# A change to a kernel

A Trainium2 kernel in Tile. Each change is traced through the code before it is run; then its result is given, and at the end why.

## The inputs

From the reference program:

~~~python
D_MODEL = 1024
BATCH = 1
SEQ = 2048
DEPTH = 2
DEC_BATCH = 8
DEC_SEQ = 1
PAST_LEN = 2048
PAGE_SIZE = 128
N_ATTN_LAYERS = (DEPTH + 1) // 2
N_DELTA_LAYERS = DEPTH // 2
MIX_W = D_MODEL
EPS = 1e-6
POOL_WINDOWS = (2, 4, 8, 16)
POOL_GROUPS = 4
POOL_W = MIX_W // 4
POOL_GC = POOL_W // POOL_GROUPS
POOL_PREFIX = max(POOL_WINDOWS) - 1
DIFF_W = MIX_W - POOL_W
DIFF_DV = 128
DIFF_HEADS = DIFF_W // DIFF_DV
DIFF_DH = DIFF_DV // 2
ROPE_THETA = 10000.0
Q_BLOCK = 128
DELTA_W = (3 * MIX_W) // 4
DELTA_DK = 128
DELTA_DV = 128
DELTA_HEADS = DELTA_W // DELTA_DV
CONV_WIDTH = 4
CONV_CH = 3 * DELTA_W
DELTA_CHUNK = 64
SG_W = MIX_W - DELTA_W
SG_GROUPS = 4
SG_GC = SG_W // SG_GROUPS
SG_CHUNK = 128
IN_E = POOL_W + 3 * DIFF_W + MIX_W
IN_O = CONV_CH + 2 * SG_W + 2 * DELTA_HEADS + MIX_W
kernel_name = 'pool_diffattn_gdn_sgmlp_hybrid_step'
~~~

The reference program's inputs, by name, type and shape:

~~~text
x_prompt: float32 [1, 2048, 1024]
x_sample: float32 [8, 1, 1024]
cache_k: float32 [1, 160, 128, 12, 64]
cache_v: float32 [1, 160, 128, 6, 128]
state_pool: float32 [1, 8, 15, 256]
state_conv: float32 [1, 8, 3, 2304]
state_delta: float32 [1, 8, 6, 128, 128]
page_table: int32 [8, 16]
norm_w: float32 [2, 1024]
w_in_e: float32 [1, 1024, 3584]
w_out_e: float32 [1, 1024, 1024]
pool_w: float32 [1, 4, 64, 64]
pool_scale: float32 [1, 256]
qn_w: float32 [1, 64]
kn_w: float32 [1, 64]
lam_qk: float32 [1, 4, 64]
subln_w: float32 [1, 128]
w_in_o: float32 [1, 1024, 3852]
w_out_o: float32 [1, 1024, 1024]
conv_w: float32 [1, 4, 2304]
a_log: float32 [1, 6]
dt_bias: float32 [1, 6]
onorm_w: float32 [1, 128]
vnorm_w: float32 [1, 4, 64]
w_s: float32 [1, 4, 128, 128]
b_s: float32 [1, 4, 128]
~~~

## The kernel

This version passes the check below. Parts that the changes do not touch are left out, as marked.

~~~python
import math
from contextlib import ExitStack, nullcontext
import numpy as np
import concourse.bass as bass
import concourse.tile as tile
from concourse import mybir
from concourse.bass import ds
from concourse.masks import make_identity
F32 = mybir.dt.float32
F32R = mybir.dt.float32r
BF16 = mybir.dt.bfloat16
I32 = mybir.dt.int32
AF = mybir.ActivationFunctionType
ALU = mybir.AluOpType
AX = mybir.AxisListType
PSUM = bass.MemoryType.PSUM
DRAM = bass.MemoryType.DRAM
P = 128
D = 1024
NT = 2048
NS = 8
NH = 6
EPS = 1e-6
NEG = -1.0e30
LAM0 = 0.8 - 0.6 * math.exp(0.0)
HALF = 1024
PAST = 2048
PAGE = 128
KT = 8
SUB = ((0, 384), (384, 384), (768, 256))
QSUB = ((0, 512), (512, 256), (768, 256))
CSUB = ((0, 342), (342, 342), (684, 340))
HW = 4 + HALF + NS
T0, T1, T2 = 4, 6, 6
VA, VB, CB = 2, 5, 14
VS, SA = "P", 2
TS = 12
PC = 1
P3 = (4, 5, 6, 7, 0, 1, 2, 3, 8, 9, 10, 11, 12, 13, 14, 15)
T5 = 4
BO, BR, BU = 2, 2, 4
DORD = (("out", 6), ("step", 5), ("merge16", 3), ("merge", 3), ("front", 1), ("blocks", 1), ("load", 0))
SP = 0
AT = dict(sc="XXDA", tr="Y", pv="B", ot="C")
W1, W2, WA, WB, WC = "P", "D", "P", "PD", "PD"
DE = "PDPPPPP"
CM = 1
BQ, QB, GB, AB = 1, 5, 1, 4
PRIO = dict(delta=1000)
OD = dict(acc="XXD", fr="C", dm="Y", rr="A", do="B", oo="B", side="C", gv0="XXD", gv1="XXD")
PB, TB = 9, 6
W0 = 4, 4, 2
WT = 0
SG, SQ, SV = 1, (1, 1, 1, 1), 3
JOBS = ("q01 q2 g0 k0 g1 p s k1 k2 g2 v0 g3 v1 g4 m v2 g5 g67".split(),
        "v01 q0 q1 g0 q2 g1 k0 g2 p s k1 g3 k2 g4 m v2 g5 g67".split())
class Net:
    def __init__(self, tc, I, O, stop=99):
        self.tc, self.nc, self.I, self.O, self.stop = tc, tc.nc, I, O, stop
        self.root = ExitStack()
        self.const = self.pool(self.root, "const", 1)
        self.sides, self.pace, self.nturn = {}, PC, 0
        self.dram = self.pool(self.root, "dram", 1, DRAM)
        self.ps, self.nbank = self.pool(self.root, "ps", 1, PSUM), {}
    def pool(self, st, name, bufs, space=None, side=None):
        kw = {} if space == DRAM else dict(reuse_waits="tile")
        if space is not None:
            kw["space"] = space
        if side is not None:
            kw["side"] = side
        return st.enter_context(self.tc.tile_pool(name=name, bufs=bufs, **kw))
    def bank(self, kind, *shape):
        tags = self.banks[kind]
        i = self.nbank.get(kind, 0)
        self.nbank[kind] = i + 1
        tag = tags[i % len(tags)]
        t = self.ps.tile([P, 512], F32, tag=tag, name=kind, bufs={"X": 2, "Y": 2}.get(tag, 1))
        n = int(np.prod(shape))
        return t[:, :n] if len(shape) == 1 else t[:, :n].rearrange(
            "p (a b) -> p a b" if len(shape) == 2 else "p (a b c) -> p a b c", **dict(zip("bc", shape[1:])))
    def constants(self):
        nc, I, c = self.nc, self.I, self.const
        self.ident = c.tile([P, P], F32, name="ident")
        make_identity(nc, self.ident)
        self.identb = c.tile([P, P], BF16, name="identb")
        make_identity(nc, self.identb)
        self.ones = c.tile([P, P], F32, name="ones")
        nc.gpsimd.memset(self.ones, 1.0)
        self.mhalf = c.tile([P, 1], F32, name="mhalf")
        nc.gpsimd.memset(self.mhalf, -0.5)
        self.eps = c.tile([P, 1], F32, name="eps")
        nc.gpsimd.memset(self.eps, EPS)
        self.ln2 = c.tile([P, 1], F32, name="ln2")
# ... lines 94 to 96 left out
    def act_set(self, i):
        nc = self.nc
        nc.scalar.add_instruction(mybir.InstLoadActFuncSet(
            name=nc.get_next_instruction_name(), act_func_set_id=i, ins=[], outs=[]))
    def rstd(self, ms, eps=EPS):
        if self.logs and eps == EPS:
            n = ms.shape[0]
            self.nc.scalar.activation(ms, ms, AF.Ln, bias=self.eps[:n])
            self.nc.scalar.activation(ms, ms, AF.Exp, scale=-0.5)
            return
        g = self.nc.gpsimd
        if eps:
            g.tensor_scalar(ms, ms, eps, None, ALU.add)
        g.tensor_tensor(ms, ms, self.mhalf[:ms.shape[0]].broadcast_to(list(ms.shape)), ALU.pow)
    def h_tile(self, src, layer, dst, n, pool, jpool, x=None, keep=None):
        nc = self.nc
        h = pool.tile([P, 4 + HALF], F32, tag="hx", name="hx")[:, :D]
        junk = h
        if x is None:
            x = h
            nc.sync.dma_start(x[:n], src)
            junk = jpool.tile([P, D], BF16, tag="hj", name="hj", bufs=1)
        ss = pool.tile([P, 1], F32, tag="hss", name="hss")
# ... lines 120 to 131 left out
    def split(self, hi, lo, src):
        self.nc.scalar.copy(hi, src)
        self.nc.vector.tensor_tensor(lo, src, hi.bitcast(F32), ALU.subtract)
    def w_unit(self, src, width):
        nc = self.nc
        n = 4 * width if width > P else 1024
        hi = self.wp.tile([P, n], F32R, tag="whi", name="whi", bufs=self.wbufs[0])
        lo = self.wp.tile([P, n], F32R, tag="wlo", name="wlo", bufs=self.wbufs[1])
        raw = self.wp.tile([P, n], F32, tag="wraw", name="wraw", bufs=self.wbufs[2])
        nc.sync.dma_start(raw, src)
        nc.scalar.copy(hi, raw)
        e = (nc.gpsimd, nc.vector)["PD".index(self.wsplit[self.turn() % len(self.wsplit)])]
        e.tensor_tensor(lo, raw, hi.bitcast(F32), ALU.subtract)
        r = lambda t: t.rearrange("p (k c) -> p k c", c=width)
        return r(hi), r(lo)
    def stream(self, srcs, ahead=2):
        q, srcs = [], list(srcs)
        def more():
            if srcs:
                q.append(self.w_unit(*srcs.pop(0)))
        for _ in range(ahead):
            more()
        def nxt():
            more()
            return q.pop(0)
        return nxt
    def mm3(self, out, ah, al, bh, bl, first, last):
        mm = self.nc.tensor.matmul
        mm(out, ah, bh, start=first, stop=False)
        mm(out, ah, bl, start=False, stop=False)
        mm(out, al, bh, start=False, stop=last)
    def tm_block(self, out, tok, units):
        for k in range(KT):
            wh, wl = units[k // 4]
            self.mm3(out, tok[0][:, k, :], tok[1][:, k, :], wh[:, k % 4, :], wl[:, k % 4, :],
                     k == 0, k == KT - 1)
    def fm_block(self, out, unit, tok):
        wh, wl = unit
        for k in range(KT):
            self.mm3(out, wh[:, k, :], wl[:, k, :], tok[0][:, k, :], tok[1][:, k, :],
                     k == 0, k == KT - 1)
    def big_pair(self, s, n):
        tag = "s" if n == 256 else "b"
        bufs = self.bigs[tag]
        w = 264 if n == 256 else n
        return [self.big.tile([P, KT, w], F32R, tag=tag + e, name=tag + e, bufs=bufs) for e in "hl"]
    def h_subs(self, half, ns, sub=QSUB):
        subs = []
        for s, (t0, n) in enumerate(sub):
            hi, lo = self.big_pair(s, n)
            m = ns if s == 2 else 0
            subs.append((hi[:, :, :n + m], lo[:, :, :n + m], half * HALF + t0, n, m))
        return subs
    def h_half(self, half, layer, src, src_s, pool, jpool, sub=SUB):
        subs = self.h_subs(half, NS if src_s is not None else 0, sub)
        for t in range(8):
            r0 = half * HALF + t * P
            self.h_tile(src[r0:r0 + P, :], layer, self.tok_tile(subs, t), P, pool, jpool)
            self.tick(self.pace)
        if src_s is not None:
            hi, lo = subs[2][:2]
            self.h_tile(src_s, layer, (hi[:, :, 256:], lo[:, :, 256:]), NS, pool, jpool)
        return subs
    def tok_tile(self, subs, t):
        for hi, lo, t0, n, ns in subs:
            o = t * P - t0 % HALF
            if 0 <= o < n:
                return hi[:, :, o:o + P], lo[:, :, o:o + P]
    def rope_tables(self):
        nc, I = self.nc, self.I
        self.qkw = self.c0.tile([P, 2, 2, 64], F32, name="qkw")
        for j, nm in enumerate(("qn_w", "kn_w")):
            w = I[nm]
            nc.sync.dma_start(self.qkw[:, j, 0, :], w.broadcast_to([P, 64]))
            for o in (0, 32):
                nc.gpsimd.tensor_copy(self.qkw[:, j, 1, o:o + 32], self.qkw[:, j, 0, 32 - o:64 - o])
        nc.gpsimd.tensor_scalar(self.qkw[:, 0], self.qkw[:, 0], 0.125, None, ALU.mult)
    def rope_half(self, pool, half, j):
        nc, I = self.nc, self.I
        t = pool.tile([P, 8, 2, 64], F32, tag="rope", name="rope", bufs=1)
        nc.sync.dma_start(t, I["rope"][half * HALF:(half + 1) * HALF].rearrange("(t p) s d -> p t s d", p=P))
        for s in range(2):
            nc.gpsimd.tensor_tensor(t[:, :, s, :], t[:, :, s, :],
                                    self.qkw[:, j, s:s + 1, :].broadcast_to([P, 8, 64]), ALU.mult)
        return t
    def qk_norm_rope(self, pool, ps, C, S, np_, nt, ng):
# ... lines 218 to 221 left out
        sq = pool.tile([P, n, 64], F32, tag="qsq", name="qsq")[:np_]
        nc.scalar.activation(sq, flat, AF.Square, scale=0.125)
        ss = pool.tile([P, n], F32, tag="qss", name="qss")[:np_]
        nc.vector.tensor_reduce(ss, sq, AX.X, ALU.add)
        a = pool.tile([P, n, 64], F32, tag="qxn", name="qxn")[:np_]
        a4 = a.rearrange("p (t g) d -> p t g d", t=nt)
        nc.vector.tensor_tensor(a4, x4, C[:, :, None, :].broadcast_to([np_, nt, ng, 64]), ALU.mult)
        b = pool.tile([P, n, 64], F32, tag="qb", name="qb")[:np_]
# ... lines 230 to 234 left out
        r = pool.tile([P, n, 64], F32, tag="qr", name="qr", bufs=3)[:np_]
# ... lines 236 to 239 left out
    def in_even(self):
        self.t5 = 5
        self.wbufs, self.wsplit = W0, WA
        self.banks = dict(acc="XXDAB", tr="Y", h="Y", side="C")
        nc, I, O = self.nc, self.I, self.O
        st = ExitStack()
# ... lines 246 to 249 left out
        nw0 = self.pool(st, "nw0", 1).tile([P, D], F32, name="nw0")
# ... lines 251 to 257 left out
        f = lambda nm, sh, dt=F32: dr.tile(sh, dt, name=nm)
# ... lines 259 to 264 left out
        W = I["w_in_e"]
        for half in range(2):
# ... lines 267 to 273 left out
            for j in JOBS[half]:
                if j[0] in "qkv":
                    kind = "qkv".index(j[0])
                    if kind < 2 and j[1] == "0":
                        rope = self.rope_half(qk, half, kind)
                        if half == 0:
                            srope = qk.tile([NS, 1, 2, 64], F32, tag="srope", name="srope")
# ... lines 281 to 306 left out
    def gate0(self, g, unit, sub, bank, pool):
        hi, lo, t0, n, ns = sub
        ps = self.bank(bank, 512)
        self.fm_block(ps[:, :n + ns], unit, (hi, lo))
        self.silu2_store(pool, ps, self.sg, g * P, t0, n, ns)
    def qkv_block(self, half, kind, cb, tp, subs, units, rope, wk):
# ... lines 313 to 320 left out
        if kind == 2:
            v = wk.tile([P, 2, 256], F32, tag="qr", name="vf", bufs=3)
# ... lines 323 to 327 left out
        if kind == 1:
            nc.sync.dma_start(rows(O["new_k_prompt"]), r)
        pt = self.bank("tr", 2, 2, P)
        for hh in range(2):
            for i in range(2):
                nc.tensor.transpose(pt[:, hh, i, :], r[:, i, hh * P:hh * P + P], self.ident)
        hi = wk.tile([P, 2, 2, P], F32R, tag="vh", name="qhi")
        lo = wk.tile([P, 2, 2, P], F32R, tag="vl", name="qlo")
# ... lines 336 to 340 left out
    def qkv_sample(self, kind, cb, sub, units, srope, wk):
# ... lines 342 to 344 left out
        if kind == 2:
            r = wk.tile([P, 1, 256], F32, tag="qr", name="sv", bufs=3)[:NS]
# ... lines 347 to 371 left out
    def pool_in(self, half, subs, nxt, wk):
        nc, I, O = self.nc, self.I, self.O
        if half == 0:
            pw = self.c0
            self.pw = pw.tile([P, 2, P], F32, name="pw")
# ... lines 377 to 380 left out
            self.psc = pw.tile([P, 2], F32, name="psc")
            nc.sync.dma_start(self.psc, I["pool_scale"][0].rearrange("(t p) -> p t", p=P), allow_slow_non_contiguous=True)
            nc.vector.tensor_scalar(self.psc, self.psc, 0.5, None, ALU.mult)
            self.icnt = pw.tile([P, 2, 16], F32, name="icnt")
            nc.sync.dma_start(self.icnt, I["icnt"])
            self.iw = pw.tile([P, 2], F32, name="iw")
            nc.sync.dma_start(self.iw, I["iw"])
            self.uhalo = pw.tile([P, 2, 16], F32, name="uhalo")
            nc.gpsimd.memset(self.uhalo, 0.0)
            self.us = pw.tile([P, 2, NS * 16], F32, name="us")
# ... lines 391 to 393 left out
        for g in range(2):
            unit = nxt()
            u = wk.tile([P, 16 + HALF], F32, tag="u", name="u", bufs=2)
# ... lines 397 to 412 left out
    def pool_sums(self, half, utiles, wk, hp):
        nc = self.nc
        for g in range(2):
            u = utiles[g]
            w1, w2 = (2, 4) if g == 0 else (8, 16)
            s = hp.tile([P, 16 + HALF], F32, tag="hx", name="us")
            L = 16 + HALF
            nc.gpsimd.tensor_tensor(s[:, 1:], u[:, 1:], u[:, :L - 1], ALU.add)
            cur, sh = s, 2
            while sh < w2:
                if sh == w1:
                    nx = hp.tile([P, 16 + HALF], F32, tag="hx", name="us")
                    nc.gpsimd.tensor_tensor(nx[64:, 2 * sh - 1:], cur[64:, 2 * sh - 1:], cur[64:, sh - 1:L - sh], ALU.add)
                    nc.gpsimd.tensor_copy(nx[:64, 16:], cur[:64, 16:])
                else:
                    nx = hp.tile([P, 16 + HALF], F32, tag="hx", name="us")
                    nc.gpsimd.tensor_tensor(nx[:, 2 * sh - 1:], cur[:, 2 * sh - 1:], cur[:, sh - 1:L - sh], ALU.add)
                cur, sh = nx, sh * 2
            if half == 0:
                d16 = wk.tile([P, 16], F32, tag="d16", name="d16")
                nc.vector.tensor_tensor(d16, cur[:, 16:32], self.icnt[:, g, :], ALU.mult)
                nc.vector.tensor_tensor(d16, d16, u[:, 16:32], ALU.subtract)
            nc.vector.scalar_tensor_tensor(u[:, 16:], cur[:, 16:], self.iw[:, g:g + 1], u[:, 16:], ALU.mult, ALU.subtract)
            if half == 0:
                nc.vector.tensor_copy(u[:, 16:32], d16)
    def pool_mix(self, half, utiles, wk):
# ... lines 439 to 441 left out
        for g in range(2):
# ... lines 443 to 449 left out
            if half == 0:
                sd = wk.tile([P, NS], F32, tag="sd", name="sd")
                for hf, w in enumerate((w1, w2)):
                    pp = slice(hf * 64, hf * 64 + 64)
                    nc.vector.tensor_reduce(sd[pp], us[pp, g, :, 16 - w:16], AX.X, ALU.add)
                nc.vector.scalar_tensor_tensor(sd, sd, self.iw[:, g:g + 1], us[:, g, :, 15], ALU.mult, ALU.subtract)
                ps = acc()
                nc.tensor.matmul(ps[:, :NS], self.pw[:, g, :], sd, start=True, stop=True)
                a = wk.tile([P, NS], F32, tag="sa", name="sa")
# ... lines 459 to 461 left out
    NJ = PAST // PAGE
    def page(self, pool, cache, b, j):
        nc = self.nc
        t = pool.tile([P, 768], F32, tag="kp", name="kp", bufs=3)
        i = b * self.NJ + j
        with self.tc.issue_after(self.mark):
            r = nc.sync.value_load(self.tab[0:1, i:i + 1], min_val=0, max_val=cache.shape[1] - 1)
        nc.sync.dma_start(t, cache[0, ds(r, 1)].rearrange("o p h d -> (o p) (h d)"))
        return t
    def store(self, dst, src):
        self.mark = self.nc.sync.dma_start(dst, src).ins
    def sample_scores(self, pool):
        nc, I, NJ = self.nc, self.I, self.NJ
        one = lambda sh, nm: pool.tile(sh, F32, name=nm, bufs=1)
        sc = one([P, NS, NJ, 12], "sc")
        for b in range(NS):
            qb = pool.tile([P, 768], F32, tag="qb", name="qb", bufs=1)
            nc.sync.dma_start(qb, self.svec[0, b:b + 1, :].broadcast_to([P, 768]))
            for j in range(NJ):
                k = self.page(pool, I["cache_k"], b, j)
                (nc.vector if j % 3 == 2 else nc.gpsimd).tensor_tensor(k, k, qb, ALU.mult)
                nc.vector.tensor_reduce(sc[:, b, j, :], k.rearrange("p (h d) -> p h d", d=64), AX.X, ALU.add)
                yield
        qn, kn = (pool.tile([P, 768], F32, tag="kp", name="qkn", bufs=3)[:NS] for _ in range(2))
# ... lines 486 to 490 left out
        sd = self.dram.tile([NS, 12], F32, name="snew")
# ... lines 492 to 494 left out
        mp = one([P, NS, 12], "mp")
        nc.vector.tensor_reduce(mp, sc.rearrange("p b j h -> p b h j"), AX.X, ALU.max)
        mpf = mp.rearrange("p b h -> p (b h)")
        pt = self.bank("side", P)
# ... lines 499 to 507 left out
        for b in range(NS):
            nc.vector.tensor_tensor(sc[:, b], sc[:, b], mp[:, b:b + 1, :].broadcast_to([P, NJ, 12]), ALU.subtract)
        nc.scalar.activation(sc, sc, AF.Exp)
        nc.vector.tensor_tensor(sn, sn, mp, ALU.subtract)
        nc.scalar.activation(sn, sn, AF.Exp)
        ls = one([P, NS, 12], "ls")
        nc.vector.tensor_reduce(ls, sc.rearrange("p b j h -> p b h j"), AX.X, ALU.add)
        pl = self.bank("side", P)
        nc.tensor.matmul(pl[:, :96], self.ones, ls.rearrange("p b h -> p (b h)"), start=True, stop=True)
        nc.vector.tensor_tensor(ls.rearrange("p b h -> p (b h)"), pl[:, :96], sn.rearrange("p b h -> p (b h)"), ALU.add)
        nc.vector.reciprocal(ls, ls)
        l2 = ls.rearrange("p b (h c) -> p b h c", c=2)
        nc.vector.tensor_scalar(l2[:, :, :, 1], l2[:, :, :, 1], self.nlam, None, ALU.mult)
        yield
        tmp = one([P, NJ, NH], "atmp")
        for b in range(NS):
            s4 = sc[:, b].rearrange("p j (h c) -> p j h c", c=2)
            cb = lambda c: l2[:, b:b + 1, :, c].broadcast_to([P, NJ, NH])
            nc.vector.tensor_tensor(self.at[:, b], s4[:, :, :, 0], cb(0), ALU.mult)
# ... lines 527 to 533 left out
        ad = self.dram.tile([NS, NH], F32, name="anew")
        nc.sync.dma_start(ad.rearrange("b h -> (b h)")[None, :], an[0:1].rearrange("p b h -> p (b h)"))
        nc.sync.dma_start(self.an8, ad)
    def sample_values(self):
        nc, I, NJ = self.nc, self.I, self.NJ
        od = self.dram.tile([NS, 768], F32, name="osamp")
        h3 = lambda a: a.rearrange("p (h d) -> p h d", d=P)
        for b in range(NS):
            acc = self.sv.tile([P, 768], F32, tag="sacc", name="sacc", bufs=1)
# ... lines 543 to 559 left out
            row = self.sv.tile([P, 768], F32, tag="kp", name="srow", bufs=3)[0:1]
# ... lines 561 to 566 left out
        o, v = (self.sv.tile([P, 768], F32, tag="kp", name="so", bufs=3)[:NS] for _ in range(2))
# ... lines 568 to 573 left out
        ss = self.sv.tile([NS, NH], F32, name="sss", bufs=1)
# ... lines 575 to 580 left out
        of = self.sv.tile([P, NH, NS], F32, name="sof", bufs=1)
        nc.vector.tensor_scalar(of, pt, self.sub_w, None, ALU.mult)
        nc.sync.dma_start(self.cat[256:, NT:].rearrange("(h p) t -> p h t", p=P), of)
    def sample_out(self, pool, hp):
        nc, I = self.nc, self.I
        x = hp.tile([P, 4 + HALF], F32, tag="hx", name="smx")[:NS, :D]
        nc.sync.dma_start(x, I["x_sample"][:, 0, :])
        cg = hp.tile([P, 4 + HALF], F32, tag="hx", name="smcg")[:, :2 * KT * NS]
# ... lines 589 to 591 left out
        hi, lo = (pool.tile([P, KT, NS], F32R, name=nm, bufs=1) for nm in ("smh", "sml"))
        nc.vector.tensor_tensor(c, c, g, ALU.mult)
        nc.vector.tensor_copy(hi, c)
        nc.vector.tensor_tensor(lo, c, hi.bitcast(F32), ALU.subtract)
        for cb in range(4):
            cs = slice(cb * 256, cb * 256 + 256)
# ... lines 598 to 605 left out
        self.nw[1] = hp.tile([P, 4 + HALF], F32, tag="hx", name="nw1")[:, :D]
        nc.sync.dma_start(self.nw[1][:NS], I["norm_w"][1:2, :].broadcast_to([NS, D]))
        self.hs = pool.tile([P, KT, NS], F32, name="hs", bufs=1)
        self.h_tile(None, 1, None, NS, hp, pool, x, self.hs)
    def tick(self, n=1, kind="delta"):
        g, p = self.sides.get(kind), PRIO.get(kind, 0)
        for _ in range(n):
            if g is None:
                break
            with self.tc.high_priority(p) if p else nullcontext():
                if next(g, 0) == 0:
                    g = self.sides[kind] = None
    def lam_const(self):
        nc, I, c = self.nc, self.I, self.const
        tmp = ExitStack()
        t = self.pool(tmp, "lam", 1)
        lq = t.tile([P, 4, 64], F32, name="lq")
        nc.sync.dma_start(lq, I["lam_qk"].rearrange("a c d -> a (c d)").broadcast_to([P, 256]))
        pr = t.tile([P, 2, 64], F32, name="lpr")
        for i in range(2):
            nc.vector.tensor_tensor(pr[:, i], lq[:, 2 * i], lq[:, 2 * i + 1], ALU.mult)
        e = c.tile([P, 2], F32, name="lexp")
        nc.vector.tensor_reduce(e, pr, AX.X, ALU.add)
        nc.scalar.activation(e, e, AF.Exp)
        self.nlam = c.tile([P, 1], F32, name="nlam")
        nc.vector.scalar_tensor_tensor(self.nlam, e[:, 1:2], -LAM0, e[:, 0:1], ALU.add, ALU.subtract)
        tmp.close()
        self.sub_w = c.tile([P, 1], F32, name="subw")
        nc.sync.dma_start(self.sub_w, I["subln_w"].rearrange("a d -> d a"), allow_slow_non_contiguous=True)
        nc.vector.tensor_scalar(self.sub_w, self.sub_w, 0.5 * (1.0 - LAM0), None, ALU.mult)
        self.at = c.tile([P, NS, self.NJ, NH], F32, name="at")
        self.an8 = c.tile([NS, NH], F32, name="an8")
        self.tab = c.tile([1, NS * self.NJ], I32, name="tab")
        nc.sync.dma_start(self.tab, I["page_table"].rearrange("b j -> (b j)")[None, :])
        self.maskb = c.tile([P, P], BF16, name="maskb")
        nc.gpsimd.memset(self.maskb, 0.0)
        nc.gpsimd.affine_select(self.maskb, self.maskb, pattern=[[-1, P]], compare_op=ALU.is_ge, fill=NEG, base=0,
                                channel_multiplier=1)
    def attention(self):
        st = ExitStack()
        nc, I = self.nc, self.I
        self.banks = AT
        kv = self.pool(st, "kv", 5)
        qp = self.pool(st, "qp", 3)
        sm = self.pool(st, "sm", 4)
        tp = self.pool(st, "tp", TB)
        pp = self.pool(st, "pp", PB)
        done = None
        for h in range(NH):
            kvt, qt = [], {}
            rev = h == NH - 1
            for j in range(4):
                cs = slice(j * 512, j * 512 + 512)
                kh = kv.tile([P, 2, 512], F32R, tag="kh", name="kh")
                kl = kv.tile([P, 2, 512], F32R, tag="kl", name="kl")
                v = kv.tile([P, 4, P], F32, tag="v", name="v")
                for s, t in ((0, kh), (1, kl)):
                    src = self.ks[h][s][:, cs].rearrange("(c d) t -> d c t", c=2)
                    for o in (0, 64):
                        nc.sync.dma_start(t[o:o + 64].bitcast(F32), src)
                j = 3 - j if rev else j
                qt[j] = q = qp.tile([P, 2, 512], F32R, tag="q", name="q")
                for s in range(2):
                    for c in range(2):
                        o = 64 * (c ^ s)
                        nc.sync.dma_start(q[o:o + 64, c, :].bitcast(F32), self.qs[h][s][64 * c:64 * c + 64, j * 512:j * 512 + 512])
                nc.sync.dma_start(v, self.vs[cs, h * P:h * P + P].rearrange("(t p) d -> p t d", p=P))
                kvt.append((kh, kl, v))
            if h == 2:
                self.sides["w_out"] = self.w_out(I["w_out_e"], [[self.wop.tile([P, KT, w], F32R, name=f"wo{c0}{e}") for e in "hl"]
                                          for c0, w in QSUB],
                           lambda: sm.tile([P, 1024], F32, tag="wr", name="wr", bufs=1), W1)
            for n, i in enumerate(reversed(range(16)) if rev else range(16)):
                self.tick(1, "w_out")
                if n % 4 == 0:
                    ss = sm.tile([P, 4], F32, tag="ss", name="ss", bufs=2)
                    ob = sm.tile([P, 4, P], F32, tag="ob", name="ob", bufs=2)
                self.attn_tile(i, kvt, qt[i // 4], ob[:, i % 4, :], ss[:, i % 4:i % 4 + 1], pp, tp, sm)
                if done:
                    self.attn_out(*done, sm)
                    done = None
                if n % 4 == 3:
                    self.rstd(ss)
                    nc.gpsimd.tensor_tensor(ob, ob, ss[:, :, None].broadcast_to([P, 4, P]), ALU.mult)
                    done = h, i // 4, ob
        self.attn_out(*done, sm)
        st.close()
    def attn_out(self, h, quad, ob, sm):
        nc = self.nc
        pt = self.bank("ot", 4, P)
        for t in range(4):
            nc.tensor.transpose(pt[:, t, :], ob[:, t, :], self.ident)
        o = sm.tile([P, 4, P], F32, tag="o", name="o", bufs=2)
        nc.scalar.mul(o, pt, self.sub_w)
        self.store(self.cat[256 + h * P:256 + h * P + P, quad * 512:quad * 512 + 512],
                   o.rearrange("p t c -> p (t c)"))
    def attn_tile(self, i, kvt, qt, o, oss, pp, tp, sm):
        nc = self.nc
        mm = nc.tensor.matmul
        nk = i + 1
        nch = (nk + 3) // 4
        q0 = (i % 4) * P
        nb = sm.tile([P, 2, 4], F32, tag="nb", name="nb")
        l = sm.tile([P, 2, 4], F32, tag="l", name="l")
        pc = []
        with self.tc.high_priority(SP) if SP else nullcontext():
            for j in range(nch):
# ... lines 713 to 715 left out
                p = pp.tile([P, 2, 512], F32, tag="p", name="p")
                for c in range(2):
                    sc = self.bank("sc", 512)
                    qc = qt[:, c, q0:q0 + P]
                    last = j == nch - 1
                    mm(sc[:, :w], qc, kh[:, c, :w], start=True, stop=False)
                    mm(sc[:, :w], qc, kl[:, c, :w], start=False, stop=not last)
                    if last:
                        mm(sc[:, n - P:n], self.identb, self.maskb, start=False, stop=True)
                    nc.vector.tensor_reduce(nb[:, c, j:j + 1], sc[:, :n], AX.X, ALU.max, negate=True)
                    nc.scalar.activation(p[:, c, :n], sc[:, :n], AF.Exp, bias=nb[:, c, j:j + 1],
                                         accum_out=l[:, c, j:j + 1])
                pc.append((p, n))
        cf = sm.tile([P, 2, 4], F32, tag="cf", name="cf")
        f = cf[:, :, :nch]
        if nch == 1:
            nc.vector.reciprocal(f, l[:, :, :1])
            nc.vector.tensor_scalar(f[:, 1, :], f[:, 1, :], self.nlam, None, ALU.mult)
        else:
            r = sm.tile([P, 2], F32, tag="r", name="r")
            m = sm.tile([P, 2], F32, tag="m", name="m")
            nc.vector.tensor_reduce(m, nb[:, :, :nch], AX.X, ALU.min)
            nc.vector.tensor_tensor(f, m[:, :, None].broadcast_to([P, 2, nch]), nb[:, :, :nch], ALU.subtract)
            nc.scalar.activation(f, f, AF.Exp)
            lf = l[:, :, :nch]
            nc.vector.tensor_tensor(lf, lf, f, ALU.mult)
            nc.vector.tensor_reduce(r, lf, AX.X, ALU.add)
            nc.vector.reciprocal(r, r)
            nc.vector.tensor_scalar(r[:, 1:2], r[:, 1:2], self.nlam, None, ALU.mult)
            nc.vector.tensor_tensor(f, f, r[:, :, None].broadcast_to([P, 2, nch]), ALU.mult)
        pv = self.bank("pv", P)
        for j in range(nch):
            p, n = pc[j]
            nc.gpsimd.tensor_tensor(p[:, 1, :n], p[:, 1, :n], cf[:, 1, j:j + 1].broadcast_to([P, n]), ALU.mult)
            turn = self.turn()
            if turn % 4 < 3:
                nc.vector.scalar_tensor_tensor(p[:, 0, :n], p[:, 0, :n], cf[:, 0, j:j + 1], p[:, 1, :n], ALU.mult, ALU.add)
            else:
                nc.gpsimd.tensor_tensor(p[:, 0, :n], p[:, 0, :n], cf[:, 0, j:j + 1].broadcast_to([P, n]), ALU.mult)
                nc.gpsimd.tensor_tensor(p[:, 0, :n], p[:, 0, :n], p[:, 1, :n], ALU.add)
            pt = self.bank("tr", 4, P)
            nt = n // P
            for t in range(nt):
                nc.tensor.transpose(pt[:, t, :], p[:, 0, t * P:t * P + P], self.ident)
            tt = tp.tile([P, 4, P], F32, tag="pt", name="pt")
            nc.scalar.copy(tt[:, :nt, :], pt[:, :nt, :])
            for t in range(nt):
                mm(pv, tt[:, t, :], kvt[j][2][:, t, :], start=j == 0 and t == 0, stop=j * 4 + t == nk - 1)
        nc.vector.tensor_copy(o, pv)
        junk = sm.tile([P, P], F32, tag="junk", name="junk", bufs=2)
        nc.scalar.activation(junk, pv, AF.Square, scale=P ** -0.5, accum_out=oss)
    def turn(self):
        self.nturn += 1
        return self.nturn
    def w_out(self, src, tiles, get, how):
        nc = self.nc
        self.wout = [(hi, lo, w) for (hi, lo), (_, w) in zip(tiles, QSUB)]
        for (hi, lo), (c0, w) in zip(tiles, QSUB):
            for k in range(0, KT, 2):
                h, l = hi[:, k:k + 2, :w], lo[:, k:k + 2, :w]
                raw = get()[:, :2 * w].rearrange("p (k c) -> p k c", c=w)
                with self.tc.issue_after(self.mark):
                    nc.sync.dma_start(raw, src[k * P:k * P + 256, c0:c0 + w].rearrange("(k p) c -> p k c", p=P))
                nc.scalar.copy(h, raw)
                e = (nc.gpsimd, nc.vector)["PD".index(how[k // 2 % len(how)])]
                e.tensor_tensor(l, raw, h.bitcast(F32), ALU.subtract)
                yield
    def out_tile(self, t0, n, cat, sg, get, x_src, dst, grps=(0, 1)):
# ... lines 784 to 793 left out
        for i, (c, g) in enumerate(cg):
            ks = slice(i * 4, i * 4 + 4)
            nc.gpsimd.tensor_tensor(c, c, g, ALU.mult)
            nc.scalar.copy(hi[:, ks], c)
            nc.vector.tensor_tensor(lo[:, ks], c, hi[:, ks].bitcast(F32), ALU.subtract)
        for i in grps:
            ps = self.bank("acc", 512)
# ... lines 801 to 809 left out
    def out_even(self):
        nc, I = self.nc, self.I
        st = ExitStack()
        self.t5 = T5
        self.banks = dict(acc="XXDA", h="Y", side="C")
        self.wp = self.pool(self.oddst, "wp", 2)
        self.wbufs = 2, 2, 1
        self.hp = hp = self.pool(self.oddst, "hp", 3)
        big = self.pool(self.oddst, "big", 1)
        self.hh, self.hl = (big.tile([P, KT, HW], F32R, name=nm) for nm in ("bh", "bl"))
# ... lines 820 to 822 left out
        self.x1 = self.dram.tile([NT + NS, D], F32, name="x1")
        self.hb = self.dram.tile([8, P, D], F32, name="hb")
        self.nw[1] = self.pool(st, "nw1", 1, side="right").tile([P, D], F32, name="nw1")
        nc.sync.dma_start(self.nw[1], I["norm_w"][1:2, :].broadcast_to([P, D]))
        get = lambda nm: (self.wp.tile([P, D], F32R, tag=nm, name=nm, bufs=2) if nm[0] == "w"
                          else wk.tile([P, D], F32, tag=nm, name=nm) if nm == "ox"
                          else wk.tile([P, 512], F32, tag=nm, name=nm, bufs=4))
        self.sides["values"] = self.sample_values()
        self.subs = self.odd_subs(0, 0)
        for n, t in enumerate(P3):
# ... lines 833 to 837 left out
            else:
                keep = hp.tile([P, 4 + HALF], F32, tag="hx", name="hk")[:, :D]
# ... lines 840 to 843 left out
    def odd_subs(self, half, ns):
        return [(*(a[:, :, 4 + t0:4 + t0 + n + (ns if t0 == 768 else 0)] for a in (self.hh, self.hl)),
                 half * HALF + t0, n, ns if t0 == 768 else 0) for t0, n in QSUB]
    def odd_consts(self, st):
        nc, I = self.nc, self.I
        c = self.pool(st, "oc", 1)
        t = lambda nm, sh, dt=F32: c.tile(sh, dt, name=nm)
# ... lines 851 to 898 left out
    def gelu2(self, pool, ps, p, w, out=None):
        nc = self.nc
        a = self.t512(pool, "ga")[:p, :w]
        out = a if out is None else out
        nc.scalar.activation(a, ps, AF.Square)
        nc.vector.tensor_scalar(a, a, 0.044715, 1.0, ALU.mult, ALU.add)
        nc.vector.tensor_tensor(a, a, ps, ALU.mult)
        nc.scalar.activation(a, a, AF.Tanh, scale=math.sqrt(2.0 / math.pi))
        nc.vector.scalar_tensor_tensor(out, a, 1.0, ps, ALU.add, ALU.mult)
        return out
    def gated_v(self, half, subs, wk, hp):
        nc = self.nc
        units = [self.nxt(), self.nxt()]
        ba = wk.tile([P, 8, 12], F32, tag="ba", name="ba")
        ss = wk.tile([P, 8, 4], F32, tag="vss", name="vss", bufs=1)
        g4 = lambda a: a.rearrange("p (t g c) -> p t g c", g=4, c=64)
        vvs = [hp.tile([P, 4 + HALF], F32, tag="hx", name="vv")[:, :D] for _ in range(2)]
        for t in range(8 + half):
# ... lines 917 to 924 left out
            s = ss[:, t, :] if t < 8 else wk.tile([NS, 4], F32, tag="vs8", name="vs8", bufs=1)
# ... lines 926 to 942 left out
    def beta_logg(self, pool, ba, p, n):
        nc = self.nc
        f = lambda nm: pool.tile([P, n, NH], F32, tag=nm, name=nm, bufs=2 if nm[0] == "b" else 1)[:p]
# ... lines 946 to 955 left out
    def odd(self):
        nc, I, O = self.nc, self.I, self.O
        st = ExitStack()
        self.banks = dict(OD, h=OD["acc"])
        self.odd_consts(st)
        wk = self.pool(st, "wk", 2)
        hp = self.hp
        dr = self.dram
        self.sg1 = dr.tile([D, NT + NS], F32, name="sg1")
        self.cat1 = dr.tile([D, NT + NS], F32, name="cat1")
        self.vd = dr.tile([NT, 256], F32, name="vd")
        self.y1 = dr.tile([2304, NT], F32, name="y1")
        W = I["w_in_o"]
# ... lines 969 to 1015 left out
        self.sides["w_out"] = self.w_out(I["w_out_o"], tiles, lambda: hp.tile([P, 4 + HALF], F32, tag="hx", name="wraw"), W2)
        def get(nm):
            if nm in ("whi", "wlo"):
                return self.wp.tile([P, D], F32R, tag=nm, name=nm, bufs=2)
            if nm[0] == "m":
                return self.t512(wk, nm)
            return hp.tile([P, 4 + HALF], F32, tag="hx", name=nm)[:, :D]
        def out(t, *grps):
            n, t0 = (P, t * P) if t < 16 else (NS, NT)
            dst = O["y_prompt"][t0:t0 + n] if t < 16 else O["y_sample"]
            self.out_tile(t0, n, self.cat1, self.sg1, get, self.x1[t0:t0 + n], dst, grps)
# ... lines 1027 to 1040 left out
    def load_half(self, hp, wk):
# ... lines 1042 to 1045 left out
        for t in range(8):
            raw = hp.tile([P, 4 + HALF], F32, tag="hx", name="hk")[:, :D]
# ... lines 1048 to 1050 left out
            nc.scalar.copy(hi, raw)
            (nc.gpsimd if t % 3 == 2 else nc.vector).tensor_tensor(lo, raw, hi.bitcast(F32), ALU.subtract)
        hi, lo = (a[:, :, 256:] for a in subs[2][:2])
        nc.vector.tensor_copy(hi, self.hs)
        nc.vector.tensor_tensor(lo, self.hs, hi.bitcast(F32), ALU.subtract)
        return subs
    def spatial(self, half, subs, wk, hp):
        nc, nxt = self.nc, self.nxt
        vvs = []
        for i in range(2):
            v = hp.tile([P, 4 + HALF], F32, tag="hx", name="vv")[:, :D].rearrange("p (t c) -> p t c", c=256)
# ... lines 1062 to 1089 left out
    def gate_block(self, wk, g, unit, sub):
        hi, lo, t0, n, ns = sub
        ps = self.bank("acc", 512)
        self.fm_block(ps[:, :n + ns], unit, (hi, lo))
        self.silu2_store(wk, ps, self.sg1, g * P, t0, n, ns)
        self.tick(self.pace)
# ... lines 1096 to 1120 left out
    def t512(self, pool, name):
        return pool.tile([P, 512], F32, tag="t512", name=name, bufs=self.t5)
    def decay(self, half, ba, wk):
        nc = self.nc
        beta, logg = self.beta_logg(wk, ba, P, 8)
        f = lambda nm: wk.tile([P, 8, NH], F32, tag=nm, name=nm)
# ... lines 1127 to 1134 left out
        nc.tensor.matmul(pl[:, :48], self.ones, lf, start=True, stop=True)
        nc.vector.tensor_tensor(kd.rearrange("p t h -> p (t h)"), pl[:, :48], G.rearrange("p t h -> p (t h)"), ALU.subtract)
        nc.scalar.activation(kd, kd, AF.Exp)
        pt = self.bank("side", P)
        nc.tensor.transpose(pt[:48, :], G.rearrange("p t h -> p (t h)"), self.ident)
        gr = wk.tile([48, P], F32, tag="gr", name="gr", bufs=1)
        nc.scalar.copy(gr, pt[:48, :])
        gd = self.dram.tile([8, NH, P], F32, name=f"grow{half}")
        nc.sync.dma_start(gd.rearrange("t h i -> (t h) i"), gr)
        return beta, nG, kd, gd
    def delta(self, half, gt, dl):
        pairs = [dict(half=half, t=t) for t in range(8)]
        items = [dict(half=half, t=t, g=g, pair=pairs[t]) for t in range(8) for g in range(2)]
        stages = dict(load=self.delta_load, front=self.delta_front, blocks=self.delta_blocks, merge16=self.delta_merge16,
                      merge=self.delta_merge, step=self.delta_step, out=self.delta_out)
        for i in range(len(items) + 6):
# ... lines 1151 to 1158 left out
    def de(self, i):
        return self.nc.vector if DE[i] == "D" else self.nc.gpsimd
    def d3(self, dl, nm, bufs, shape=(3, P)):
        return dl.tile([P, *shape], F32, tag=nm, name=nm, bufs=bufs)
# ... lines 1163 to 1175 left out
    def delta_front(self, x, gt, dl):
# ... lines 1177 to 1181 left out
        if g == 0:
            y["gs"] = []
            y["N"] = self.d3(dl, "N", 2, (6, P))
            y["ss"], y["qe"] = (dl.tile([P, 6], F32, tag=nm, name=nm, bufs=3) for nm in ("kss", "qe"))
# ... lines 1186 to 1188 left out
        A = self.d3(dl, "A", AB)
# ... lines 1190 to 1193 left out
        el = dl.tile([P, 3], F32, tag="el", name="el", bufs=5)
# ... lines 1195 to 1208 left out
        hi, lo = (dl.tile([P, 3, 2, P], F32R, tag=nm, name=nm, bufs=b) for nm, b in (("qh", 1), ("cm", CM)))
        nc.scalar.copy(hi, qk)
        self.de(6).tensor_tensor(lo, qk, hi.bitcast(F32), ALU.subtract)
        f = lambda a: a.rearrange("p a b -> p (a b)")
        for o, n in ((0, 2), (2, 1)):
# ... lines 1214 to 1221 left out
    def delta_blocks(self, y, gt, dl):
        nc = self.nc
        B = 16
        nb = P // B
        n = NH * nb
        nm = f"{y['half']}{y['t']}"
        N, ss, qe = y["N"], y["ss"], y["qe"]
        s, c = (dl.tile([P, NH], F32, tag=nm, name=nm, bufs=3) for nm in ("ks", "kc"))
# ... lines 1230 to 1236 left out
        w = lambda name, sh, bufs: dl.tile(sh, F32, tag=name, name=name, bufs=bufs)
        cp = w("ncp", [P, NH, B], 1)
        m = self.d3(dl, "cm", CM, (NH, P))
        self.de(3).tensor_tensor(m.rearrange("p h (b c) -> p h b c", c=B), N.rearrange("p h (b c) -> p h b c", c=B),
                                 self.bmask[:, None].broadcast_to([P, NH, nb, B]), ALU.mult)
        nc.vector.tensor_reduce(cp, m.rearrange("p h (b c) -> p h c b", c=B), AX.X, ALU.add)
        dn = self.dram.tile([NH, P, B], F32, name=f"dn{nm}")
# ... lines 1244 to 1251 left out
        for i in range(B - 1, 0, -1):
            r = B - i
            tv = tmp[:, :i, :r]
            nc.vector.tensor_tensor(tv, nn[:, :i, i:i + 1].broadcast_to([n, i, r]),
                                    U0[:, i:i + 1, i:].broadcast_to([n, i, r]), ALU.mult)
            nc.vector.tensor_tensor(U0[:, :i, i:], U0[:, :i, i:], tv, ALU.subtract)
        nc.vector.tensor_copy(u[:, 1], U0.rearrange("p a b -> p b a"))
        ud = self.dram.tile([2, NH, P, B], F32, name=f"ud{nm}")
# ... lines 1260 to 1263 left out
    def delta_merge16(self, y, gt, dl):
        nc = self.nc
        mm = nc.tensor.matmul
        B = 16
# ... lines 1268 to 1270 left out
        for x in y["gs"]:
            hs = slice(x["g"] * 3, x["g"] * 3 + 3)
            U, T = self.d3(dl, "U", BU), self.d3(dl, "T", 2)
# ... lines 1274 to 1285 left out
        for x in y["gs"]:
# ... lines 1287 to 1289 left out
            for o in (0, 32, 64):
                J = slice(o, o + 32)
# ... lines 1292 to 1295 left out
            for o in (0, 32, 64):
                J = slice(o, o + 32)
                nc.vector.tensor_tensor(T[J, :, J], T[J, :, J], pt[J], ALU.subtract)
            nc.vector.tensor_tensor(U, U, pu, ALU.subtract)
    def delta_merge(self, y, gt, dl):
        nc = self.nc
# ... lines 1302 to 1310 left out
        for x in y["gs"]:
# ... lines 1312 to 1317 left out
            J, L = pairs[0]
# ... lines 1319 to 1322 left out
            J, L = pairs[0]
            nc.scalar.mul(T[L, :, J], pu[L], -1.0)
        H = P // 2
# ... lines 1326 to 1336 left out
    def delta_step(self, x, gt, dl):
        nc = self.nc
        mm = nc.tensor.matmul
        k, q, kt, A, U = (x[n] for n in ("k", "q", "kt", "A", "U"))
        g, c0 = x["g"], x["c0"]
        S = self.S[g]
# ... lines 1343 to 1354 left out
        r = self.d3(dl, "re", BR)
        nc.vector.tensor_tensor(r, vt, p1, ALU.subtract)
        p2 = self.bank("rr", 3, P)
        for i in range(3):
# ... lines 1359 to 1369 left out
        o, ss = self.d3(dl, "o", BO), dl.tile([P, 3], F32, tag="oss", name="oss", bufs=2)
# ... lines 1371 to 1376 left out
    def delta_out(self, x, gt, dl):
        nc = self.nc
        pt = self.bank("oo", 3, P)
        for i in range(3):
            nc.tensor.transpose(pt[:, i, :], x["o"][:, i, :], self.ident)
        o, g, c0 = self.d3(dl, "o", BO), x["g"], x["c0"]
        nc.scalar.mul(o, pt, self.onw)
        nc.sync.dma_start(self.cat1[g * 384:g * 384 + 384, c0:c0 + P].rearrange("(h p) t -> p h t", p=P), o)
    def sample_delta(self, wk, hp):
        nc, I, O = self.nc, self.I, self.O
# ... lines 1387 to 1389 left out
        arena = hp.tile([P, 4 + HALF], F32, tag="hx", name="arena")
        used = [0]
        def f(nm, sh):
            n = int(np.prod(sh[1:]))
            a = arena[:sh[0], used[0]:used[0] + n]
            used[0] += n
            return a if len(sh) == 2 else a.rearrange("p (a b) -> p a b", b=sh[2])
# ... lines 1397 to 1418 left out
        bd = self.dram.tile([2, NH, NS], F32, name="sbgd")
# ... lines 1420 to 1433 left out
        def load(b):
            s = hp.tile([P, 4 + HALF], F32, tag="hx", name="s0")[:, :768].rearrange("p (h v) -> p h v", v=P)
            nc.sync.dma_start(s, sd[0, b].rearrange("h k v -> k h v"))
            return s
# ... lines 1438 to 1446 left out
        nc.vector.tensor_tensor(dlt, po[:, :, 0], bb[:, 1, :], ALU.mult)
        nc.vector.scalar_tensor_tensor(dlt, v, 0.5, dlt, ALU.mult, ALU.subtract)
        nc.vector.tensor_tensor(dlt, dlt, bb[:, 0, :], ALU.mult)
        nc.vector.tensor_tensor(o, po[:, :, 1], bb[:, 1, :], ALU.mult)
# ... lines 1451 to 1457 left out
        dd = self.dram.tile([NH, NS, P], F32, name="sdd")
        nc.sync.dma_start(dd.rearrange("h b v -> (h b) v"), dr)
        def load2(b, g):
            s = hp.tile([P, 4 + HALF], F32, tag="hx", name="s1")[:, :768].rearrange("p (h v) -> p h v", v=P)
            nc.sync.dma_start(s[:, :3], sd[0, b, g:g + 3].rearrange("h k v -> k h v"))
            nc.sync.dma_start(s[:, 3:], dd[g:g + 3, b:b + 1, :].rearrange("h o v -> o h v").broadcast_to([P, 3, P]))
            return s[:, :3], s[:, 3:], b, g
# ... lines 1465 to 1483 left out
    def sample_sg(self, wk):
        nc, I, O = self.nc, self.I, self.O
        nc.sync.dma_start(O["new_sg_v_sample"], self.vv_s)
        w0 = wk.tile([NS, 2, 4], F32, tag="w0", name="w0", bufs=1)
        nc.sync.dma_start(w0[:, 0, :], I["w_st"][:, 0, 0:1].rearrange("g o -> o g").broadcast_to([NS, 4]), allow_slow_non_contiguous=True)
        nc.sync.dma_start(w0[:, 1, :], I["b_s"][0, :, 0:1].rearrange("g o -> o g").broadcast_to([NS, 4]), allow_slow_non_contiguous=True)
        m = wk.tile([NS, 4, 64], F32, tag="sgm", name="sgm", bufs=1)
# ... lines 1491 to 1497 left out
        d = wk.tile([P, 2, NS], F32, tag="sgd", name="sgd", bufs=1)
        nc.vector.scalar_tensor_tensor(d, pt, 0.25, self.us_s, ALU.mult, ALU.mult)
        nc.sync.dma_start(self.cat1[768:, NT:].rearrange("(g p) b -> p g b", p=P), d)
    def run(self):
        self.constants()
        self.in_even()
        wst, self.oddst, self.svst = ExitStack(), ExitStack(), ExitStack()
        self.sv = self.pool(self.svst, "sv", 1, side="right")
        self.wop = self.pool(wst, "wo", 1, side="right")
        if self.stop > 1:
            self.attention()
        if self.stop > 2:
            self.out_even()
        wst.close()
        if self.stop > 3:
            self.odd()
        self.oddst.close()
        self.root.close()
OUTS = {
# ... lines 1517 to 1524 left out
def prepare(inputs):
    A = {k: np.ascontiguousarray(v) for k, v in inputs.items()}
# ... lines 1527 to 1551 left out
    d["w_st"] = np.ascontiguousarray(A["w_s"][0].transpose(0, 2, 1))
    sc = np.pad(A["state_conv"][0], ((0, 0), (0, 1), (0, 0)))
    d["state_conv_t"] = np.ascontiguousarray(sc.transpose(2, 0, 1)).reshape(2304, NS * 4)
    j, i = np.arange(P)[:, None], np.arange(P)[None, :]
    d["lmask"] = ((j // 32 == i // 32) & (j // 16 % 2 == 0) & (i // 16 % 2 == 1)).astype(np.float32)
# ... lines 1557 to 1568 left out
_ORDER = ("y_prompt", "y_sample", "new_k_prompt", "new_v_prompt", "new_k_sample", "new_v_sample", "new_pool_prompt",
          "new_pool_sample", "new_conv_prompt", "new_conv_sample", "new_delta_prompt", "new_delta_sample",
          "new_sg_v_sample")
def kernel(**inputs):
# ... lines 1573 to 1576 left out
    I = {k: nc.dram_tensor(f"in_{k}", a.shape, mybir.dt.from_np(a.dtype), kind="ExternalInput").ap()
         for k, a in arrays.items()}
    O = {k: nc.dram_tensor(f"out_{k}", s, F32, kind="ExternalOutput").ap() for k, s in OUTS.items()}
# ... lines 1580 to 1598 left out
~~~

## The check

Each version is built for the chip and then run in the instruction-level simulator with its race detector on. The run must end, and the outputs must be finite and agree with the reference within bounds. A version can fail by a data race, a semaphore race, a deadlock, NaN or inf, wrong values, a read of memory that it has not written, or a refusal by the build. The simulator fills memory that was never written with NaN and refuses most reads of bytes that still belong to an earlier tile. Tile gives a tile its slot at its first write; tiles of one tag take their slots in the order in which the code first writes them, while other ready work may be reordered; a deadlock over slots is found when the kernel is built. The race detector takes semaphore waits and drains, with what follows from them, as order. Queue order serves between TensorE's matmuls and transposes, except in the row-tile case below; on another engine it does not order a compute instruction's write after an earlier compute instruction's read, whatever the distance. It also counts as data races, when nothing orders them, two engines on one PSUM bank and 32-partition quadrant, reads included; two matmuls from different row tiles of one tiling mode into one bank and quadrant; and two Pool instructions in which different Q7 cores both read or both write the same 16 partitions, the cores being counted from each operand's start partition. A wait on an engine's compute instruction covers its earlier compute instructions. Most reads of SBUF or PSUM bytes last written under another tensor's name are refused, padding included.

## Change 1, to the kernel above

~~~diff
--- before.py
+++ after.py
@@ -41,7 +41,7 @@
 BO, BR, BU = 2, 2, 4
 DORD = (("out", 6), ("step", 5), ("merge16", 3), ("merge", 3), ("front", 1), ("blocks", 1), ("load", 0))
 SP = 0
-AT = dict(sc="XXDA", tr="Y", pv="B", ot="C")
+AT = dict(sc="XXDAC", tr="Y", pv="B", ot="Y")
 W1, W2, WA, WB, WC = "P", "D", "P", "PD", "PD"
 DE = "PDPPPPP"
 CM = 1
@@ -630,6 +630,9 @@
         self.nlam = c.tile([P, 1], F32, name="nlam")
         nc.vector.scalar_tensor_tensor(self.nlam, e[:, 1:2], -LAM0, e[:, 0:1], ALU.add, ALU.subtract)
         tmp.close()
+        self.nl2 = c.tile([P, 2], F32, name="nl2")
+        nc.gpsimd.memset(self.nl2, 1.0)
+        nc.vector.tensor_copy(self.nl2[:, 1:2], self.nlam)
         self.sub_w = c.tile([P, 1], F32, name="subw")
         nc.sync.dma_start(self.sub_w, I["subln_w"].rearrange("a d -> d a"), allow_slow_non_contiguous=True)
         nc.vector.tensor_scalar(self.sub_w, self.sub_w, 0.5 * (1.0 - LAM0), None, ALU.mult)
@@ -735,24 +738,20 @@
             r = sm.tile([P, 2], F32, tag="r", name="r")
             m = sm.tile([P, 2], F32, tag="m", name="m")
             nc.vector.tensor_reduce(m, nb[:, :, :nch], AX.X, ALU.min)
-            nc.vector.tensor_tensor(f, m[:, :, None].broadcast_to([P, 2, nch]), nb[:, :, :nch], ALU.subtract)
+            nc.gpsimd.tensor_tensor(f, m[:, :, None].broadcast_to([P, 2, nch]), nb[:, :, :nch], ALU.subtract)
             nc.scalar.activation(f, f, AF.Exp)
             lf = l[:, :, :nch]
             nc.vector.tensor_tensor(lf, lf, f, ALU.mult)
+            nc.gpsimd.tensor_tensor(f, f, self.nl2[:, :, None].broadcast_to([P, 2, nch]), ALU.mult)
             nc.vector.tensor_reduce(r, lf, AX.X, ALU.add)
             nc.vector.reciprocal(r, r)
-            nc.vector.tensor_scalar(r[:, 1:2], r[:, 1:2], self.nlam, None, ALU.mult)
             nc.vector.tensor_tensor(f, f, r[:, :, None].broadcast_to([P, 2, nch]), ALU.mult)
         pv = self.bank("pv", P)
         for j in range(nch):
             p, n = pc[j]
-            nc.gpsimd.tensor_tensor(p[:, 1, :n], p[:, 1, :n], cf[:, 1, j:j + 1].broadcast_to([P, n]), ALU.mult)
-            turn = self.turn()
-            if turn % 4 < 3:
-                nc.vector.scalar_tensor_tensor(p[:, 0, :n], p[:, 0, :n], cf[:, 0, j:j + 1], p[:, 1, :n], ALU.mult, ALU.add)
-            else:
-                nc.gpsimd.tensor_tensor(p[:, 0, :n], p[:, 0, :n], cf[:, 0, j:j + 1].broadcast_to([P, n]), ALU.mult)
-                nc.gpsimd.tensor_tensor(p[:, 0, :n], p[:, 0, :n], p[:, 1, :n], ALU.add)
+            nc.gpsimd.tensor_scalar(p[:, 1, :n], p[:, 1, :n], cf[:, 1, j:j + 1], None, ALU.mult)
+            e = nc.gpsimd if self.turn() % 3 == 0 else nc.vector
+            e.scalar_tensor_tensor(p[:, 0, :n], p[:, 0, :n], cf[:, 0, j:j + 1], p[:, 1, :n], ALU.mult, ALU.add)
             pt = self.bank("tr", 4, P)
             nt = n // P
             for t in range(nt):
@@ -761,7 +760,7 @@
             nc.scalar.copy(tt[:, :nt, :], pt[:, :nt, :])
             for t in range(nt):
                 mm(pv, tt[:, t, :], kvt[j][2][:, t, :], start=j == 0 and t == 0, stop=j * 4 + t == nk - 1)
-        nc.vector.tensor_copy(o, pv)
+        nc.gpsimd.tensor_copy(o, pv)
         junk = sm.tile([P, P], F32, tag="junk", name="junk", bufs=2)
         nc.scalar.activation(junk, pv, AF.Square, scale=P ** -0.5, accum_out=oss)
     def turn(self):
~~~

### Trace

1. The diff, in order.
 - `AT`: `sc` takes tags X, X, D, A, C in rotation; `ot` moves from tag C to tag Y, which `tr` uses.
 - `lam_const`: new constant `nl2` [128, 2], a Pool memset to 1.0, then a VectorE copy of `nlam` into column 1.
 - `attn_tile`, branch `nch > 1`: the subtract into `f` moves to Pool; a Pool multiply of `f` by `nl2` is added; the VectorE scaling of `r[:, 1:2]` goes.
 - Loop over `j`: the Pool multiply by a broadcast becomes a Pool `tensor_scalar` with pointer `cf[:, 1, j:j + 1]`; the combining step becomes one `scalar_tensor_tensor` on Pool every third turn, else on VectorE.
 - End: `nc.vector.tensor_copy(o, pv)` becomes `nc.gpsimd.tensor_copy(o, pv)`.

2. PSUM tags. `bank` gives X and Y two buffers each and every other tag one. In attention the tags are X(2), Y(2), D, A, B, C, which make 8 banks of 2 KiB, the whole of PSUM. Before the change it was X(2), D, A, Y(2), B, C: the same set. No bank is added.

3. Does the `sc` rotation hold? `tags[i % 5]` gives X, X, D, A, C. For the first tile, `nch` = 1, c = 0 takes X and c = 1 takes X; the next tile takes D and A, then C and X. Each score bank is read by `tensor_reduce` and the Exp activation inside the same iteration, so it is released by instructions already written. At tile 15, 4 chunks × 2 give eight banks, and none needs a later one to be released. Tag C is also used by `side`, but `AT` has no `side` key, and the `w_out` generator calls no `bank`. The rotation closes.

4. Does `ot` on Y interlock with `tr`? `attn_out` runs after `attn_tile` returns, and its `pt` is read by `nc.scalar.mul(o, pt, self.sub_w)` at once. The `tr` tiles are read by `nc.scalar.copy(tt[:, :nt, :], pt[:, :nt, :])`. Each user is complete before the next first write in code order, so two slots suffice. The shape is 4 × 128 = 512 fp32, one bank. No cycle is formed.

5. `nl2`: who writes column 1 before its read? The memset writes both columns on Pool, and the VectorE copy rewrites column 1 from `nlam`, made a few lines above by `scalar_tensor_tensor`. The WAW between Pool and VectorE is in one tile's access history, so Tile places the wait. Later, `self.nl2[:, :, None].broadcast_to([P, 2, nch])` reads [128, 2, nch] under the same name. The `const` pool is opened at the root and stays open. Its growth is 8 bytes per partition before padding, which is negligible.

6. Arithmetic of the coefficients. Formerly r = 1/sum per component, r[1] multiplied by `nlam`, f = f·r. Now `lf = l·f` is taken with the unscaled `f`, and afterwards `f` is multiplied by (1, nlam). The Pool write to `f` comes after the VectorE read of `f` in code order, a WAR that Tile tracks. The reduce over `lf` does not touch `f`. Then f·r gives exp·nlam/sum, equal up to rounding. For `nch == 1` the branch keeps its `tensor_scalar` on `f[:, 1, :]`. The values agree.

7. Pool neighbours. The subtract writes `f` on partitions 0–127, ScalarE takes Exp and VectorE reads it, then the Pool multiply follows. All start at partition 0, so core k touches only its own 16 partitions, and no different cores meet. All operands (`m`, `nb`, `nl2`, `cf`) are in SBUF pool `sm`. These are legal for Pool as far as memory goes.

8. Pool `tensor_scalar` with a [P, 1] pointer: `p` and `cf` are SBUF fp32. A Pool `tensor_scalar` with an immediate already occurs in `rope_tables`. A Pool `scalar_tensor_tensor` occurs nowhere printed; the Trainium skill does not say whether Pool takes that form. The question stays open, but the next steps do not depend on it.

9. The turn count: `self.turn() % 3 == 0` sends the first trip of three to VectorE or Pool according to the counter left by `w_unit`. Either way `p[:, 0, :n]` is written once from `p[:, 0]`, `cf` and `p[:, 1]`, after the Pool scaling of `p[:, 1]`. Tracked dependences carry both routes, and the removed branch's second Pool add carried no wait that others needed.

10. The last hunk. `pv = self.bank("pv", P)` with `pv="B"`: `bank` returns `t[:, :n]` of `self.ps.tile([P, 512], F32, ...)`, and `self.ps` is made by `self.pool(self.root, "ps", 1, PSUM)`. So `pv` is PSUM, 128 partitions × 512 bytes of one bank, the matmul accumulator. The copy `nc.gpsimd.tensor_copy(o, pv)` makes it the input of a Pool instruction. `o` is `ob[:, i % 4, :]` in SBUF. Is there a route that moves the copy off Pool? It is named `nc.gpsimd`, not `nc.any`, so no engine choice is left to the scheduler. The PSUM page of the Trainium skill says GpSimd has neither read nor write ports to PSUM, and that any such instruction with a PSUM operand fails the back end's verifier.

11. Is the line reached? `run` calls `self.attention()` when `self.stop > 1`; the default is 99. Every `attn_tile` call ends with this line, first at h = 0, i = 0, and it stands outside any condition. So the instruction is in the kernel 6 × 16 = 96 times. The other reader, `nc.scalar.activation(junk, pv, AF.Square, ...)`, is ScalarE and legal.

12. Weighing. The banks, tags, `nl2` and the coefficient algebra close. The Pool read of `pv` breaks a hardware operand rule on every schedule, and it is met while the kernel is being built, before any race or value could be seen. The unsettled Pool `scalar_tensor_tensor` would fall in the same class if it were refused. The forecast is that the build refuses the kernel.

Verdict before the run: the build refuses it (chance of passing: 2 in 100).

### Result

The version was refused by the build.

~~~text
ValueError: I-10339: Engine Pool is invalid for TensorScalarPtr instruction. Must be DVE. A scalar_tensor_tensor runs only on the Vector engine (DVE), and the compiler refuses the program. Use nc.vector.scalar_tensor_tensor
  line 1580, in kernel: Net(tc, I, O).run()
  line 1507, in run: self.attention()
  line 686, in attention: self.attn_tile(i, kvt, qt[i // 4], ob[:, i % 4, :], ss[:, i % 4:i % 4 + 1], pp, tp, sm)
  line 754, in attn_tile: e.scalar_tensor_tensor(p[:, 0, :n], p[:, 0, :n], cf[:, 0, j:j + 1], p[:, 1, :n], ALU.mult, ALU.add)
~~~

## Trying a fix

The message refuses a scalar_tensor_tensor on Pool, which only VectorE may run. Line 754 calls `e.scalar_tensor_tensor`, and the added line `e = nc.gpsimd if self.turn() % 3 == 0 else nc.vector` makes `e` Pool on every third turn. Step 8 left this form open. The Pool `tensor_scalar` with a `cf` pointer comes earlier in the same trip and was not refused. The Pool turn therefore needs two legal instructions, a pointer multiply and an add; sending all turns to VectorE would drop the change's split. Step 10's fault still waits: `nc.gpsimd.tensor_copy(o, pv)` reads PSUM, which Pool cannot reach. ScalarE can read `pv`, so a copy there mends it and keeps the work off VectorE.

~~~diff
--- before.py
+++ after.py
@@ -751,6 +751,9 @@
             p, n = pc[j]
             nc.gpsimd.tensor_scalar(p[:, 1, :n], p[:, 1, :n], cf[:, 1, j:j + 1], None, ALU.mult)
-            e = nc.gpsimd if self.turn() % 3 == 0 else nc.vector
-            e.scalar_tensor_tensor(p[:, 0, :n], p[:, 0, :n], cf[:, 0, j:j + 1], p[:, 1, :n], ALU.mult, ALU.add)
+            if self.turn() % 3 == 0:
+                nc.gpsimd.tensor_scalar(p[:, 0, :n], p[:, 0, :n], cf[:, 0, j:j + 1], None, ALU.mult)
+                nc.gpsimd.tensor_tensor(p[:, 0, :n], p[:, 0, :n], p[:, 1, :n], ALU.add)
+            else:
+                nc.vector.scalar_tensor_tensor(p[:, 0, :n], p[:, 0, :n], cf[:, 0, j:j + 1], p[:, 1, :n], ALU.mult, ALU.add)
             pt = self.bank("tr", 4, P)
             nt = n // P
@@ -761,5 +764,5 @@
             for t in range(nt):
                 mm(pv, tt[:, t, :], kvt[j][2][:, t, :], start=j == 0 and t == 0, stop=j * 4 + t == nk - 1)
-        nc.gpsimd.tensor_copy(o, pv)
+        nc.scalar.copy(o, pv)
         junk = sm.tile([P, P], F32, tag="junk", name="junk", bufs=2)
         nc.scalar.activation(junk, pv, AF.Square, scale=P ** -0.5, accum_out=oss)
~~~

Pool now runs only `tensor_scalar` and `tensor_tensor` on SBUF operands that start at partition 0, and both readers of `pv` are on ScalarE. Tile tracks the in-place pair and the new writer of `ob`. No tile is added. The remaining risks are a later refusal of the pointer form on Pool, and the space for `nl2`, since the SBUF total rests on left-out lines. The bank rotations appear to close, so a pass is likely. Chance of passing: 85 in 100.

The patched version passed the check.

The run confirms that the build accepts the Pool pair, pointer `tensor_scalar` then `tensor_tensor`, and the ScalarE copy of `pv`; the patched version was not run on a chip. The patch cures the fault. It gives up the fused form on Pool's turn, now two instructions, and Pool's copy, while the three-turn split and the relief of VectorE stay. No run tested the copy's hunk alone.

## Why change 1 failed

`scalar_tensor_tensor` is a Vector-only instruction; that rule comes from the compiler's message. Before the change the Pool arm was two `tensor_tensor` calls, so Pool never received it. `turn()` also counts `w_unit` calls, but any three consecutive turns include a multiple of 3. The second rule, that Pool cannot access PSUM, is on the Trainium skill's PSUM page; `nc.vector.tensor_copy(o, pv)` had kept to it.

On a chip. The build refuses this version, so no program exists and nothing reaches a chip.

The trace in hindsight. The refusal was forecast through another cause. Steps 10 and 11 rested on `nc.gpsimd.tensor_copy(o, pv)`, a real operand fault but not the one reported: in code order the loop's `scalar_tensor_tensor` stands before that copy within each tile. Which tile first takes the Pool turn depends on the counter that `in_even` leaves, and that rests on left-out lines. Step 8 picked out the deciding instruction and left it open; the message closes that doubt, and the pass of the patched version settles the Pool `tensor_scalar` with a pointer. There `o` is copied by `nc.scalar`, so no run shows how the build would have met the PSUM read. The recounts hold: 8 banks, and 6 × 16 = 96 calls. Two details are wrong, and neither changes a conclusion. Step 7 puts `nl2` in the pool `sm`; `lam_const` makes it in the `const` pool, which is SBUF all the same. Step 11 says that every call ends with the copy; the `junk` tile and the Square activation follow it.

To carry over. When a change moves an instruction to Pool, check that Pool accepts that instruction at all, as well as where its operands lie: here `scalar_tensor_tensor` was Vector-only and the `pv` operand was in PSUM.
